# A change to a kernel

A Trainium2 kernel in raw Bass. Each change is traced through the code before it is run; then its result is given, and at the end why.

## The inputs

From the reference program:

~~~python
D_MODEL = 1024
BATCH = 1
SEQ = 256
DEPTH = 2
HEAD_DIM = 64
D_MIX = D_MODEL
NSA_HEADS = (D_MIX // 2) // HEAD_DIM
NSA_KV_HEADS = 2
NSA_GROUP = NSA_HEADS // NSA_KV_HEADS
CMP_LEN = 32
CMP_STRIDE = 16
CMP_HIDDEN = 256
SLC_BLOCK = 64
SLC_TOPK = 16
WINDOW = 512
WIN_BLOCK = 128
SEL_QBLOCK = 64
N_BRANCH = 3
CONV_CH = D_MIX // 4
CONV_K = 31
RET_HEADS = (D_MIX // 4) // HEAD_DIM
RET_CHUNK = 128
ROPE_BASE = 10000.0
D_FF = ((8 * D_MODEL // 3 + 255) // 256) * 256
N_EXPERTS = 8
TOP_K = 2
MOE_BLOCK = 256
NSA_Q_W = NSA_HEADS * HEAD_DIM
NSA_KV_W = NSA_KV_HEADS * HEAD_DIM
NSA_GATE_W = NSA_HEADS * N_BRANCH
RET_W = RET_HEADS * HEAD_DIM
IN_SPLITS = (NSA_Q_W, NSA_KV_W, NSA_KV_W, NSA_KV_W, NSA_KV_W, NSA_KV_W, NSA_KV_W, NSA_GATE_W, 2 * CONV_CH, RET_W, RET_W, RET_W, RET_W)
D_IN = NSA_Q_W + 6 * NSA_KV_W + NSA_GATE_W + 2 * CONV_CH + 4 * RET_W
NEG_INF = -1e30
FORCE_SCORE = 1e9
EPS = 1e-6
kernel_name = 'hybrid_nsa_conformer_retention_moe'
def setup_inputs(seed: int = 0) -> dict:
    key = jax.random.key(seed)
    ks = jax.random.split(key, 20)
    L = DEPTH
    ND = (DEPTH + 1) // 2
    NM = DEPTH // 2
    nrm = lambda k, shape, s: jax.random.normal(k, shape, jnp.float32) * s
    return {
        'x': nrm(ks[0], (BATCH, SEQ, D_MODEL), 1.0),
        'ln_attn': 1.0 + nrm(ks[1], (L, D_MODEL), 0.1),
        'w_in': nrm(ks[2], (L, D_MODEL, D_IN), D_MODEL ** -0.5),
        'cmp_pe': nrm(ks[3], (L, 2, CMP_LEN, HEAD_DIM), 0.1),
        'cmp_w1': nrm(ks[4], (L, 2, CMP_LEN * HEAD_DIM, CMP_HIDDEN), (CMP_LEN * HEAD_DIM) ** -0.5),
        'cmp_w2': nrm(ks[5], (L, 2, CMP_HIDDEN, HEAD_DIM), CMP_HIDDEN ** -0.5),
        'conv_w': nrm(ks[6], (L, CONV_K, CONV_CH), CONV_K ** -0.5),
        'conv_b': nrm(ks[7], (L, CONV_CH), 0.02),
        'conv_ln_g': 1.0 + nrm(ks[8], (L, CONV_CH), 0.1),
        'conv_ln_b': nrm(ks[9], (L, CONV_CH), 0.02),
        'conv_pw': nrm(ks[10], (L, CONV_CH, CONV_CH), CONV_CH ** -0.5),
        'ret_gn': 1.0 + nrm(ks[11], (L, RET_W), 0.1),
        'w_out': nrm(ks[12], (L, D_MIX, D_MODEL), D_MIX ** -0.5),
        'ln_ffn': 1.0 + nrm(ks[13], (L, D_MODEL), 0.1),
        'ffn_w13': nrm(ks[14], (ND, D_MODEL, 2 * D_FF), D_MODEL ** -0.5),
        'ffn_w2': nrm(ks[15], (ND, D_FF, D_MODEL), D_FF ** -0.5),
        'router': nrm(ks[16], (NM, D_MODEL, N_EXPERTS), D_MODEL ** -0.5),
        'moe_w13': nrm(ks[17], (NM, N_EXPERTS, D_MODEL, 2 * D_FF), D_MODEL ** -0.5),
        'moe_w2': nrm(ks[18], (NM, N_EXPERTS, D_FF, D_MODEL), D_FF ** -0.5),
        'ln_final': 1.0 + nrm(ks[19], (D_MODEL,), 0.1),
    }
def setup_inputs(seed=0):
    import zlib
    import numpy as np
    out = dict(_drawn_inputs(seed))
    spreads = {}
    factors = {'conv_ln_b': 3.084}
    for name, (base, spread) in spreads.items():
        noise = np.random.default_rng([zlib.crc32(name.encode()), seed]).standard_normal(out[name].shape)
        drawn = base * np.exp(spread * noise) if base else spread * noise
        out[name] = __import__('jax').numpy.asarray(drawn.astype(out[name].dtype))
    for name, factor in factors.items():
        out[name] = (out[name] * factor).astype(out[name].dtype)
    return out
~~~

## The kernel

This version passes the check below. Parts that the changes do not touch are left out, as marked.

~~~python
from contextlib import ExitStack
import numpy as np
import concourse.bass as bass
from concourse import mybir
F32 = mybir.dt.float32
F32R = mybir.dt.float32r
I32 = mybir.dt.int32
ALU = mybir.AluOpType
ACT = mybir.ActivationFunctionType
AX = mybir.AxisListType
P = 128
D = 1024
T = 256
NT = T // P
KD = D // P
DEPTH = 2
HD = 64
HEADS = 8
HPG = 4
CMP_STRIDE, CMP_LEN, CMP_HID = 16, 32, 256
NBLK = T // CMP_STRIDE - CMP_LEN // CMP_STRIDE + 1
CB = 16
CONV_CH, CONV_K = 256, 31
NC = CONV_CH // P
RET_HEADS = 4
D_FF = 2816
FC = 256
STEPS = D_FF // FC
EXPERTS = 8
SCALE = HD ** -0.5
NEG = -1e30
EPS, LN_EPS = 1e-6, 1e-5
ARENA = 22330
SLOTS = 3
SLOT = 6144
FFN_ITEM = KD * 2 * FC + (FC // P) * D
MIX_ITEMS = (KD * 768, KD * 768, KD * 536, KD * 768, 16 * CMP_HID + 2 * P, 16 * CMP_HID + 2 * HD + 2 * CONV_CH,
             KD * 512, KD * 512)
MIX_OFF = [sum(MIX_ITEMS[:n]) * P for n in range(len(MIX_ITEMS) + 1)]
MIX_FILLS = [len([m for m in range(len(MIX_ITEMS)) if m % SLOTS == s]) for s in range(SLOTS)]
FFN_FILLS = [len([m for m in range(STEPS) if m % SLOTS == s]) for s in range(SLOTS)]
CONSTS = {}
CONST_COLS = 0
for _name, _n in (("ident", P), ("causal", P), ("cmp_add", NT * CB), ("cmp_keep", NT * CB), ("head_block", HEADS),
                  ("cos", NT * HD), ("sin", NT * HD), ("decay", RET_HEADS * T), ("before", P), ("ones", P),
                  ("slot", NT * P), ("earlier", EXPERTS * EXPERTS)):
    CONSTS[_name] = (CONST_COLS, _n)
    CONST_COLS += _n
PARAMS = {}
PARAM_COLS = 0
# ... lines 51 to 54 left out
UNITS = [(br, g, i, c, n) for br in range(2) for g in range(2) for i, c, n in ((0, 0, 4), (1, 0, 2), (1, 2, 2))]
CONV_PARTS = 8
MIXER = (
# ... lines 58 to 67 left out
PSUM_GROUPS = {"norm": 4, "q": 1, "ks": 1, "score": 1, "kcv": 1, "cg": 1, "ca": 1, "probT": 1, "vsw": 1, "pv": 1,
# ... lines 69 to 71 left out
BANKS = 8
LAST_READ = (("ks", 0, 0), ("ca", 0, 0), ("rqk", 1, 0), ("rvg", 1, 0), ("cmpkv", 0, 0), ("conv_pw", 0, 0),
             ("out", 0, 1), ("out", 1, 1))
LAST_STEP = [max(j for j in range(STEPS) if j % SLOTS == s) for s in range(SLOTS)]
LAST_ITEM = [max(m for m in range(len(MIX_ITEMS)) if m % SLOTS == s) for s in range(SLOTS)]
GROUP = {}
# ... lines 78 to 83 left out
def spread(ap, axis, n):
    u = ap.unsqueeze(axis)
    shape = list(u.shape)
    shape[axis] = n
    return u.broadcast_to(shape)
def hybrid_trunk_kernel(nc, x_in, consts_in, params_in, mix_in, ffn_in, moe_in, router_in, final_in, out):
    with ExitStack() as ctx:
        def sb(name, shape, dt=F32):
            return ctx.enter_context(nc.sbuf_tensor(name, shape, dt))
        def sem(name):
            return ctx.enter_context(nc.semaphore(name))
        ps = ctx.enter_context(nc.psum_tensor("ps", [P, BANKS, 512], F32))
# ... lines 96 to 105 left out
        def arena_of():
            at = [0]
            def view(name, shape):
                n = int(np.prod(shape[1:]))
                v = arena[:, at[0]:at[0] + n]
                at[0] += n
                assert at[0] <= ARENA, (name, at[0])
                dims = " ".join(f"a{i}" for i in range(1, len(shape)))
                return v.rearrange(f"p ({dims}) -> p {dims}", **{f"a{i}": shape[i] for i in range(1, len(shape))})
            return view
# ... lines 116 to 167 left out
        cnt = ffn("cnt", [P, EXPERTS])
        cmx = ffn("cmx", [P, 1])
        over = sb("over", [P, 1], I32)
        pick = ffn("pick", [P, NT, P])
        spill = ffn("spill", [P, NT, P])
        spillT = ffn("spillT", [P, T])
        xeT = ffn("xeT", [P, KD, P])
        ye = ffn("ye", [P, 2, 512])
        res = xn
        bank_full = [sem(f"bank_full{b}") for b in range(BANKS)]
        bank_free = [sem(f"bank_free{b}") for b in range(BANKS)]
        slot_full = [sem(f"slot_full{s}") for s in range(SLOTS)]
        s_in = sem("s_in")
        s_x = sem("s_x")
        s_zero = sem("s_zero")
        s_ss = sem("s_ss")
        s_ms = sem("s_ms")
        s_root = sem("s_root")
        s_xn = sem("s_xn")
        s_amax = sem("s_amax")
        s_exp = sem("s_exp")
        s_cs2 = sem("s_cs2")
        s_cexp = sem("s_cexp")
        s_cprob = sem("s_cprob")
        s_conv = sem("s_conv")
        s_cvar = sem("s_cvar")
        s_croot = sem("s_croot")
        s_cln = sem("s_cln")
        s_rvar = sem("s_rvar")
        s_rroot = sem("s_rroot")
        s_ret = sem("s_ret")
        s_osum = sem("s_osum")
        v_done = sem("v_done")
        a_done = sem("a_done")
        s_up = sem("s_up")
        s_silu = sem("s_silu")
        s_gated = sem("s_gated")
        s_gtp = sem("s_gtp")
        s_gT = sem("s_gT")
        s_down = sem("s_down")
        s_dense = sem("s_dense")
        s_logit = sem("s_logit")
        s_lcopy = sem("s_lcopy")
        s_m1 = sem("s_m1")
        s_rexp = sem("s_rexp")
        s_sel = sem("s_sel")
        s_rankp = sem("s_rankp")
        s_over = sem("s_over")
        s_pick = sem("s_pick")
        s_spill = sem("s_spill")
        s_gather = sem("s_gather")
        s_xeT = sem("s_xeT")
        s_spt = sem("s_spt")
        s_sptc = sem("s_sptc")
        s_ye = sem("s_ye")
        s_scat = sem("s_scat")
        s_xadd = sem("s_xadd")
        s_res = sem("s_res")
        s_out = sem("s_out")
        def const(name, n=None):
            a, w = CONSTS[name]
            return cst[:, a:a + (n or w)]
        def param(l, name):
            a, w = PARAMS[name]
            return par[:, l, a:a + w]
        ident = const("ident")
        INPUTS = 5
        def bank(l, stage, k=0, j=0):
            return ps[:, GROUP[(l, stage, k, j)][0], :]
        def full(eng, l, stage, k=0, j=0):
            b, n = GROUP[(l, stage, k, j)]
            eng.wait_ge(bank_full[b], n)
        def freed(eng, l, stage, k=0, j=0):
            b, n = GROUP[(l, stage, k, j)]
            eng.wait_ge(bank_free[b], n)
        def is_full(ins, l, stage, k=0, j=0):
            ins.then_inc(bank_full[GROUP[(l, stage, k, j)][0]], 1)
        def is_free(ins, l, stage, k=0, j=0):
            ins.then_inc(bank_free[GROUP[(l, stage, k, j)][0]], 1)
        def mix_fill(l, m):
            s = m % SLOTS
            return l * (MIX_FILLS[s] + FFN_FILLS[s]) + m // SLOTS + 1
        def ffn_base(l, s):
            return l * (MIX_FILLS[s] + FFN_FILLS[s]) + MIX_FILLS[s]
        def item(m):
            return ring[:, m % SLOTS, 0:MIX_ITEMS[m]]
        block = ctx.enter_context(nc.Block())
        @block.sync
        def _(sp):
            sp.dma_start(x[:], x_in.rearrange("(i p) d -> p i d", p=P)).then_inc(s_x, 16)
            sp.dma_start(cst[:], consts_in).then_inc(s_in, 16)
            sp.dma_start(par[:], params_in).then_inc(s_in, 16)
            def ffn_items(l, u0, tiles, src):
                for j in range(STEPS):
                    s = j % SLOTS
                    if j >= SLOTS:
                        sp.wait_ge(s_down, u0 + tiles * (j - SLOTS + 1))
                    else:
                        full(sp, l, *LAST_READ[LAST_ITEM[s]])
                        if l:
                            sp.wait_ge(s_down, u0 - STEPS + LAST_STEP[s] + 1)
                    sp.dma_start(ring[:, s, :], src(j)).then_inc(slot_full[s], 16)
            for l in range(DEPTH):
                for m, n in enumerate(MIX_ITEMS):
                    s = m % SLOTS
                    if m >= SLOTS:
                        full(sp, l, *LAST_READ[m - SLOTS])
                    elif l:
                        sp.wait_ge(s_down, NT * (LAST_STEP[s] + 1))
                    src = mix_in[l, MIX_OFF[m]:MIX_OFF[m + 1]].rearrange("(p n) -> p n", p=P)
                    sp.dma_start(item(m), src).then_inc(slot_full[s], 16)
                    if l == 0 and m == 1:
                        sp.dma_start(router[:], router_in).then_inc(s_in, 16)
                        sp.dma_start(gfin[:], final_in).then_inc(s_in, 16)
                if l == 0:
                    ffn_items(0, 0, NT, lambda j: ffn_in[j])
                else:
                    with sp.Fori(0, EXPERTS) as e:
                        ffn_items(1, NT * STEPS + e * STEPS, 1, lambda j: moe_in[e * STEPS + j])
            sp.wait_ge(s_over, 1)
            more = sp.value_load(over[0:1, 0:1], min_val=0, max_val=1)
            with sp.If(more > 0):
                with sp.Fori(0, EXPERTS) as e:
                    ffn_items(1, NT * STEPS + (EXPERTS + e) * STEPS, 1, lambda j: moe_in[e * STEPS + j])
            for i in range(NT):
                sp.wait_ge(s_res, i + 1)
                sp.dma_start(out[i * P:(i + 1) * P, :], res[:, i, :]).then_inc(s_out, 16)
            sp.wait_ge(s_out, NT * 16)
        @block.tensor
        def _(pe):
            def mm(o, lhsT, rhs, first, last):
                return nc.tensor.matmul(o, lhsT, rhs, start=first, stop=last, skip_group_check=True)
            def flip(o, a):
                return nc.tensor.transpose(o, a, ident)
            def begin(l, stage, k=0, j=0):
                b, n = GROUP[(l, stage, k, j)]
                if n > 1:
                    pe.wait_ge(bank_free[b], n - 1)
                return ps[:, b, :]
            def landed(l, m):
                pe.wait_ge(slot_full[m % SLOTS], 16 * mix_fill(l, m))
            def width_major(o, m, width, col):
                w = item(m).rearrange("p (k n) -> p k n", k=KD)
                for k in range(KD):
                    last = mm(o, w[:, k, col:col + P], hT[:, k, :], k == 0, k == KD - 1)
                return last
            def token_major(o, m, i, col, n):
                w = item(m).rearrange("p (k n) -> p k n", k=KD)
                for k in range(KD):
                    last = mm(o, hT[:, k, i * P:(i + 1) * P], w[:, k, col:col + n], k == 0, k == KD - 1)
                return last
# ... lines 319 to 533 left out
            def up(b, i, s, lhsT, half):
                w = ring[:, s, 0:KD * 2 * FC].rearrange("p (k n) -> p k n", k=KD)
                for k in range(4 * half, 4 * half + 4):
                    last = mm(ps[:, b, :], lhsT[:, k, i * P:(i + 1) * P], w[:, k, :], k == 0, k == KD - 1)
                if half:
                    last.then_inc(s_up, 1)
            def turn(b, u):
                pe.wait_ge(s_gated, u + 1)
                if not isinstance(u, int) or u > 0:
                    pe.wait_ge(s_gT, u)
                for c in range(FC // P):
                    last = flip(ps[:, 3, c * P:(c + 1) * P], gated[:, b, c * P:(c + 1) * P])
                last.then_inc(s_gtp, 1)
            def down(b, u, s, y0, first, final):
                pe.wait_ge(s_gT, u + 1)
                w = ring[:, s, KD * 2 * FC:].rearrange("p (c n) -> p c n", c=FC // P)
                for c in range(FC // P):
                    for n in range(2):
                        last = mm(ps[:, y0 + n, :], gT[:, b, c, :], w[:, c, n * 512:(n + 1) * 512],
                                  first and c == 0, final and c == FC // P - 1)
                last.then_inc(s_down, 1)
            def steps(tiles, lhsT, u0, base, before_sums=None):
                def unit(j, g, i):
                    v = j * tiles + i
                    u = u0 + v + g * (SLOTS * tiles)
                    if i == 0:
                        pe.wait_ge(slot_full[j % SLOTS], 16 * (base[j % SLOTS] + (j // SLOTS + 1) + g))
                    if not isinstance(u, int) or u > 1:
                        pe.wait_ge(s_gated, u - 1)
                    up(v % 3, i, j % SLOTS, lhsT, 0)
                    if v:
                        turn((v - 1) % 3, u - 1)
                    up(v % 3, i, j % SLOTS, lhsT, 1)
                    if v == 1 and before_sums is not None:
                        before_sums()
                    if v:
                        jp, ip = divmod(v - 1, tiles)
                        down((v - 1) % 3, u - 1, jp % SLOTS, 4 + 2 * ip, jp == 0, False)
                for j in range(2):
                    for i in range(tiles):
                        unit(j, 0, i)
                with pe.Fori(0, (STEPS - 2) // SLOTS) as g:
                    for j in range(2, 2 + SLOTS):
                        for i in range(tiles):
                            unit(j, g, i)
            def last_down(tiles, u0):
                v = tiles * STEPS - 1
                turn(v % 3, u0 + v)
                down(v % 3, u0 + v, (STEPS - 1) % SLOTS, 4 + 2 * (tiles - 1), False, True)
            def dense():
                for q in range(4):
                    freed(pe, 0, "norm", 1, q)
                steps(NT, hT, 0, [ffn_base(0, s) for s in range(SLOTS)])
                last_down(NT, 0)
            def gather(n):
                pe.wait_ge(s_pick, n + 1)
                for half in range(2):
                    for q in range(4):
                        c = 4 * half + q
                        for i in range(NT):
                            last = mm(ps[:, 6 + half, q * P:(q + 1) * P], xn[:, i, c * P:(c + 1) * P],
                                      pick[:, i, :], i == 0, i == NT - 1)
                    last.then_inc(s_gather, 1)
            def experts(rnd):
                n0 = rnd * (EXPERTS + 1)
                if rnd:
                    pe.wait_ge(s_xadd, 4 * EXPERTS)
                gather(n0)
                with pe.Fori(0, EXPERTS) as e:
                    ex = e + rnd * EXPERTS
                    ue = NT * STEPS + ex * STEPS
                    pe.wait_ge(s_xeT, 2 * (n0 + e) + 2)
                    steps(1, xeT, ue, [ffn_base(1, s) + FFN_FILLS[s] * ex for s in range(SLOTS)],
                          lambda: pe.wait_ge(s_ye, 2 * ex))
                    pe.wait_ge(s_xadd, 4 * ex)
                    gather(n0 + e + 1)
                    last_down(1, ue)
                    pe.wait_ge(s_spill, ex + 1)
                    pe.wait_ge(s_gT, ue + STEPS)
                    for i in range(NT):
                        last = flip(ps[:, 3, i * P:(i + 1) * P], spill[:, i, :])
                    last.then_inc(s_spt, 1)
                    pe.wait_ge(s_sptc, ex + 1)
                    pe.wait_ge(s_xeT, 2 * (n0 + e) + 4)
                    for i in range(NT):
                        for n in range(2):
                            if i == 0:
                                pe.wait_ge(s_ye, 2 * ex + (n + 1))
                            else:
                                pe.wait_ge(s_xadd, 4 * ex + (n + 1))
                            mm(ps[:, 6 + n, :], spillT[:, i * P:(i + 1) * P], ye[:, n, :], True, True)\
                                .then_inc(s_scat, 1)
            pe.wait_ge(s_in, INPUTS * 16 - 16)
            mixer(0)
            dense()
            mixer(1)
            for q in range(4):
                freed(pe, 1, "norm", 1, q)
            for i in range(NT):
                for k in range(KD):
                    last = mm(ps[:, 0, i * EXPERTS:(i + 1) * EXPERTS], hT[:, k, i * P:(i + 1) * P], router[:, k, :],
                              k == 0, k == KD - 1)
            last.then_inc(s_logit, 1)
            pe.wait_ge(s_sel, 1)
            n = EXPERTS + 1
            mm(ps[:, 1, 0:n], const("before"), sel[:, 0, :], True, True)
            mm(ps[:, 1, n:2 * n], const("before"), sel[:, 1, :], True, False)
            mm(ps[:, 1, n:2 * n], const("ones"), sel[:, 0, :], False, True)
            mm(ps[:, 1, 2 * n:3 * n], const("ones"), sel[:, 0, :], True, False)
            mm(ps[:, 1, 2 * n:3 * n], const("ones"), sel[:, 1, :], False, True).then_inc(s_rankp, 1)
            pe.wait_ge(s_over, 1)
            experts(0)
            more = pe.value_load(over[0:1, 0:1], min_val=0, max_val=1)
            with pe.If(more > 0):
                experts(1)
        @block.scalar
        def _(act):
            A = nc.scalar.activation
            def rms_squares(n):
                for i in range(NT):
                    A(xn[:, i, :], x[:, i, :], ACT.Square, accum_out=stat[:, 0, i:i + 1]).then_inc(s_ss, 1)
                act.wait_ge(s_ms, n + 1)
                A(stat[:, 2, :], stat[:, 1, :], ACT.Sqrt).then_inc(s_root, 1)
            def mixer(l):
                for stage, k in MIXER:
                    if stage == "norm":
                        if k == 0 and l == 0:
                            act.wait_ge(s_x, 16)
                        elif k == 0:
                            act.wait_ge(s_dense, 4)
                        else:
                            for q in range(4):
                                freed(act, l, "out", q // 2, q % 2)
                        rms_squares(2 * l + k)
                    elif stage == "q":
                        full(act, l, stage, k)
                        is_free(A(qT[:, 2 * k:2 * k + 2, :], bank(l, stage, k).rearrange("p (c t) -> p c t", c=2),
                                  ACT.Copy), l, stage, k)
                    elif stage == "cg":
                        full(act, l, stage)
                        is_free(A(sig[:], bank(l, stage).rearrange("p (c t) -> p c t", c=NC), ACT.Sigmoid), l, stage)
                    elif stage == "vsw":
                        full(act, l, stage)
                        is_free(A(vv[:].rearrange("p i b g d -> p (i b g d)"), bank(l, stage), ACT.Copy), l, stage)
                    elif stage == "rvg":
                        full(act, l, stage, k)
                        o = bank(l, stage, k)
# ... lines 681 to 739 left out
                                     bias=b[:, c:c + 1], scale=g[:, c:c + 1])
                        is_free(last, l, stage)
                    elif stage == "attn_sum":
                        full(act, l, stage, k)
                        is_free(A(catT[:, 0:4, k * P:(k + 1) * P],
                                  bank(l, stage, k).rearrange("p (q t) -> p q t", q=4), ACT.Copy), l, stage, k)
                    elif stage in ("conv_pw", "retcat"):
                        full(act, l, stage)
                        m = 4 if stage == "conv_pw" else 6
                        is_free(A(catT[:, m:m + 2, :], bank(l, stage).rearrange("p (q t) -> p q t", q=2), ACT.Copy),
                                l, stage)
            def turned(b, u):
                if not isinstance(u, int) or u > 1:
                    act.wait_ge(s_down, u - 1)
                act.wait_ge(s_gtp, u + 1)
                A(gT[:, b, :, :], ps[:, 3, 0:FC].rearrange("p (c t) -> p c t", c=FC // P), ACT.Copy)\
                    .then_inc(s_gT, 1)
            def steps(tiles, u0):
                def unit(j, g, i):
                    v = j * tiles + i
                    u = u0 + v + g * (SLOTS * tiles)
                    if v:
                        turned((v - 1) % 3, u - 1)
                    if not isinstance(u, int) or u > 1:
                        act.wait_ge(s_gated, u - 1)
                    act.wait_ge(s_up, u + 1)
                    A(silu[:, v % 3, :], ps[:, v % 3, 0:FC], ACT.Silu).then_inc(s_silu, 1)
                for j in range(2):
                    for i in range(tiles):
                        unit(j, 0, i)
                with act.Fori(0, (STEPS - 2) // SLOTS) as g:
                    for j in range(2, 2 + SLOTS):
                        for i in range(tiles):
                            unit(j, g, i)
            def dense():
                steps(NT, 0)
                turned((NT * STEPS - 1) % 3, NT * STEPS - 1)
            def experts(rnd):
                n0 = rnd * (EXPERTS + 1)
                def picked(n):
                    for half in range(2):
                        act.wait_ge(s_gather, 2 * n + (half + 1))
                        for q in range(4):
                            c = 4 * half + q
                            last = A(xeT[:, c, :], ps[:, 6 + half, q * P:(q + 1) * P], ACT.Copy,
                                     scale=param(1, "ln_ffn")[:, c:c + 1])
                        last.then_inc(s_xeT, 1)
                picked(n0)
                with act.Fori(0, EXPERTS) as e:
                    ex = e + rnd * EXPERTS
                    ue = NT * STEPS + ex * STEPS
                    steps(1, ue)
                    picked(n0 + e + 1)
                    turned((STEPS - 1) % 3, ue + STEPS - 1)
                    act.wait_ge(s_spt, ex + 1)
                    A(spillT[:], ps[:, 3, 0:T], ACT.Copy).then_inc(s_sptc, 1)
                    act.wait_ge(s_down, ue + STEPS)
                    if rnd:
                        act.wait_ge(s_scat, 4 * EXPERTS)
                    act.wait_ge(s_scat, 4 * ex)
                    A(ye[:, 0, :], ps[:, 4, :], ACT.Copy).then_inc(s_ye, 1)
                    A(ye[:, 1, :], ps[:, 5, :], ACT.Copy).then_inc(s_ye, 1)
            act.wait_ge(s_in, INPUTS * 16 - 16)
            mixer(0)
            dense()
            mixer(1)
            act.wait_ge(s_m1, 2)
            A(rwork[:, 1, :, :], rwork[:, 0, :, :], ACT.Exp).then_inc(s_rexp, 1)
            act.wait_ge(s_over, 1)
            experts(0)
            more = act.value_load(over[0:1, 0:1], min_val=0, max_val=1)
            with act.If(more > 0):
                experts(1)
            act.wait_ge(s_xadd, 4 * EXPERTS)
            rms_squares(2 * DEPTH)
        @block.vector
        def _(dve):
            V = nc.vector
            made = [0]
            def link(ins):
                made[0] += 1
                ins.then_inc(v_done, 1)
                dve.wait_ge(v_done, made[0])
            def rms_apply(n, gain=None):
                dve.wait_ge(s_ss, NT * (n + 1))
                V.tensor_scalar(stat[:, 1, :], stat[:, 0, :], 1.0 / D, EPS, ALU.mult, ALU.add).then_inc(s_ms, 1)
                dve.wait_ge(s_root, n + 1)
                link(V.reciprocal(stat[:, 3, :], stat[:, 2, :]))
                if gain is None:
                    for i in range(NT):
                        V.tensor_scalar(xn[:, i, :], x[:, i, :], stat[:, 3, i:i + 1], None, ALU.mult)\
                            .then_inc(s_xn, 1)
                else:
                    for i in range(NT):
                        V.scalar_tensor_tensor(out=res[:, i, :], in0=x[:, i, :], scalar=stat[:, 3, i:i + 1],
                                               in1=gain, op0=ALU.mult, op1=ALU.mult).then_inc(s_res, 1)
            def conv_part(l, part):
                w = param(l, "conv_w").rearrange("p (c k) -> p c k", c=NC)
                b = param(l, "conv_b")
                taps = range(part * CONV_K // CONV_PARTS, (part + 1) * CONV_K // CONV_PARTS)
                for k in taps:
                    for c in range(NC):
                        win = hc[:, c, k:k + T]
                        o = cacc[:, (CONV_K - 1 - k) % 2, c, :]
                        if k == 0:
                            ins = V.tensor_scalar(o, win, w[:, c, 0:1], b[:, c:c + 1], ALU.mult, ALU.add)
                        else:
                            ins = V.scalar_tensor_tensor(out=o, in0=win, scalar=w[:, c, k:k + 1],
                                                         in1=cacc[:, (CONV_K - k) % 2, c, :], op0=ALU.mult,
                                                         op1=ALU.add)
                    if k == CONV_K - 1:
                        ins.then_inc(s_conv, 1)
                    else:
                        link(ins)
            def mixer(l):
                for stage, k in MIXER:
                    if stage == "norm":
                        rms_apply(2 * l + k)
                        gain = param(l, "ln_attn" if k == 0 else "ln_ffn")
                        for q in range(4):
                            i, half = divmod(q, 2)
                            full(dve, l, stage, k, q)
                            is_free(V.tensor_tensor(hT[:, 4 * half:4 * half + 4, i * P:(i + 1) * P],
                                                    bank(l, stage, k, q).rearrange("p (c t) -> p c t", c=4),
                                                    spread(gain[:, 4 * half:4 * half + 4], 2, P), ALU.mult),
                                    l, stage, k, q)
                    elif stage == "ks":
                        full(dve, l, stage)
# ... lines 868 to 890 left out
                    elif stage == "score":
# ... lines 892 to 894 left out
                        link(V.tensor_reduce(amax[:, k, 0:n], bank(l, stage, k).rearrange("p (n k) -> p n k", n=n),
                                             AX.X, ALU.max))
                        V.tensor_scalar(nmax[:, k, 0:n], amax[:, k, 0:n], -SCALE, None, ALU.mult)\
                            .then_inc(s_amax, 1)
                    elif stage == "pv":
# ... lines 900 to 971 left out
                    elif stage == "retnorm":
# ... lines 973 to 975 left out
                        link(V.tensor_reduce(st[:, 0, :], r3, AX.X, ALU.add))
                        link(V.tensor_scalar(st[:, 1, :], st[:, 0, :], 1.0 / HD, None, ALU.mult))
                        link(V.tensor_tensor(r3, r3, spread(st[:, 1, :], 2, HD), ALU.subtract))
                        link(V.tensor_tensor(q3, r3, r3, ALU.mult))
# ... lines 980 to 991 left out
                    elif stage == "convT":
                        full(dve, l, stage)
                        link(V.tensor_reduce(clst[:, 0, :], bank(l, stage).rearrange("p (i c) -> p i c", i=NT), AX.X,
                                             ALU.add))
                        link(V.tensor_scalar(clst[:, 1, :], clst[:, 0, :], 1.0 / CONV_CH, None, ALU.mult))
                        is_free(V.tensor_tensor(cln[:], bank(l, stage).rearrange("p (i c) -> p i c", i=NT),
                                                spread(clst[:, 1, :], 2, CONV_CH), ALU.subtract), l, stage)
# ... lines 999 to 1018 left out
                            is_free(V.tensor_tensor(xs, bank(l, stage, k, i), xs, ALU.add), l, stage, k, i)
            def steps(tiles, u0):
                def unit(j, g, i):
                    v = j * tiles + i
                    u = u0 + v + g * (SLOTS * tiles)
                    if not isinstance(u, int) or u > 1:
                        dve.wait_ge(s_gtp, u - 1)
                    dve.wait_ge(s_silu, u + 1)
                    V.tensor_tensor(gated[:, v % 3, :], ps[:, v % 3, FC:2 * FC], silu[:, v % 3, :], ALU.mult)\
                        .then_inc(s_gated, 1)
                for j in range(2):
                    for i in range(tiles):
                        unit(j, 0, i)
                with dve.Fori(0, (STEPS - 2) // SLOTS) as g:
                    for j in range(2, 2 + SLOTS):
                        for i in range(tiles):
                            unit(j, g, i)
            def dense():
                steps(NT, 0)
                dve.wait_ge(s_down, NT * STEPS)
                for i in range(NT):
                    for n in range(2):
                        xs = x[:, i, n * 512:(n + 1) * 512]
                        V.tensor_tensor(xs, ps[:, 4 + 2 * i + n, :], xs, ALU.add).then_inc(s_dense, 1)
            def routing():
                dve.wait_ge(s_logit, 1)
                lg = logit
                V.memset(sel[:], 0.0)
                V.memset(gate[:], 0.0)
                link(V.tensor_copy(lg[:], ps[:, 0, 0:NT * EXPERTS].rearrange("p (i e) -> p i e", i=NT)))
                tie = const("earlier").rearrange("p (e f) -> p e f", e=EXPERTS)
                for i in range(NT):
                    mine, other = spread(lg[:, i, :], 2, EXPERTS), spread(lg[:, i, :], 1, EXPERTS)
                    V.tensor_tensor(rcmp[:, 0, i, :, :], other, mine, ALU.is_gt)
                    link(V.tensor_tensor(rcmp[:, 1, i, :, :], other, mine, ALU.is_equal))
                    link(V.tensor_tensor(rcmp[:, 2, i, :, :], rcmp[:, 1, i, :, :], tie, ALU.mult))
                    link(V.tensor_tensor(rcmp[:, 0, i, :, :], rcmp[:, 0, i, :, :], rcmp[:, 2, i, :, :], ALU.add))
                link(V.tensor_reduce(rwork[:, 3, :, :], rcmp[:, 0, :, :, :], AX.X, ALU.add))
                link(V.tensor_reduce(rmax[:, 0, :], lg[:], AX.X, ALU.max))
                V.tensor_scalar(sel[:, :, 0:EXPERTS], rwork[:, 3, :, :], 1.5, None, ALU.is_lt).then_inc(s_sel, 1)
                for i in range(NT):
                    V.tensor_scalar(rwork[:, 0, i, :], lg[:, i, :], rmax[:, 0, i:i + 1], None, ALU.subtract)\
                        .then_inc(s_m1, 1)
                dve.wait_ge(s_sel, 1)
                dve.wait_ge(s_rexp, 1)
                link(V.tensor_tensor(rwork[:, 2, :, :], rwork[:, 1, :, :], sel[:, :, 0:EXPERTS], ALU.mult))
                link(V.tensor_reduce(rmax[:, 1, :], rwork[:, 2, :, :], AX.X, ALU.add))
                link(V.reciprocal(rmax[:, 0, :], rmax[:, 1, :]))
                link(V.tensor_tensor(gate[:, :, 0:EXPERTS], rwork[:, 2, :, :], spread(rmax[:, 0, :], 2, EXPERTS),
                                     ALU.mult))
                dve.wait_ge(s_rankp, 1)
                n = EXPERTS + 1
                V.tensor_copy(rank[:], ps[:, 1, 0:2 * n].rearrange("p (i e) -> p i e", i=NT))
                link(V.tensor_reduce(cmx[:], ps[:, 1, 2 * n:2 * n + EXPERTS], AX.X, ALU.max))
                V.tensor_scalar(over[:], cmx[:], P + 0.5, None, ALU.is_gt).then_inc(s_over, 1)
                dve.wait_ge(s_over, 1)
            def experts(rnd):
                n0 = rnd * (EXPERTS + 1)
                slots = const("slot").rearrange("p (r s) -> p r s", r=NT)[:, rnd, :]
                def picks(dst, by, e, done):
                    for i in range(NT):
                        last = V.tensor_scalar(dst[:, i, :], slots, rank[:, i, bass.ds(e, 1)], by[:, i, bass.ds(e, 1)],
                                               ALU.is_equal, ALU.mult)
                    last.then_inc(done, 1)
                if rnd:
                    dve.wait_ge(s_gather, 2 * n0)
                picks(pick, sel, 0, s_pick)
                with dve.Fori(0, EXPERTS) as e:
                    ex = e + rnd * EXPERTS
                    dve.wait_ge(s_gather, 2 * (n0 + e) + 2)
                    picks(pick, sel, e + 1, s_pick)
                    dve.wait_ge(s_spt, ex)
                    picks(spill, gate, e, s_spill)
                    steps(1, NT * STEPS + ex * STEPS)
                    for i in range(NT):
                        for n in range(2):
                            dve.wait_ge(s_scat, 4 * ex + (2 * i + n + 1))
                            xs = x[:, i, n * 512:(n + 1) * 512]
                            V.tensor_tensor(xs, ps[:, 6 + n, :], xs, ALU.add).then_inc(s_xadd, 1)
            V.memset(hc[:], 0.0)
            link(V.memset(blocks[:], 0.0))
            dve.wait_ge(s_in, INPUTS * 16 - 16)
            mixer(0)
            dense()
            mixer(1)
            routing()
            experts(0)
            more = dve.value_load(over[0:1, 0:1], min_val=0, max_val=1)
            with dve.If(more > 0):
                experts(1)
            rms_apply(2 * DEPTH, gain=gfin[:])
        @block.gpsimd
        def _(pool):
            pass
def _constants():
    c = np.zeros((P, CONST_COLS), np.float32)
    def put(name, v):
        a, n = CONSTS[name]
        c[:, a:a + n] = np.asarray(v, np.float32).reshape(P, n)
    p = np.arange(P)
    put("ident", np.eye(P))
    put("causal", np.where(p[None, :] <= p[:, None], 0.0, NEG))
    tok = p[:, None, None] + P * np.arange(NT)[None, :, None]
    blk = np.arange(CB)[None, None, :]
    seen = (blk * CMP_STRIDE + CMP_LEN - 1 <= tok) & (blk < NBLK)
    put("cmp_add", np.where(seen, 0.0, NEG))
    put("cmp_keep", seen)
    put("head_block", p[:, None] // CB == np.arange(HEADS)[None, :])
    half = HD // 2
    inv = np.float32(10000.0) ** (-np.arange(half, dtype=np.float32) / np.float32(half))
    ang = (tok.astype(np.float32) * inv[None, None, :]).astype(np.float32)
    put("cos", np.concatenate([np.cos(ang), np.cos(ang)], -1))
    put("sin", np.concatenate([-np.sin(ang), np.sin(ang)], -1))
    lg = np.log1p(-np.exp2(-5.0 - np.arange(RET_HEADS)))
    rel = np.arange(T)[None, None, :] - p[:, None, None]
    put("decay", np.where(rel >= 0, np.exp(np.maximum(rel, 0) * lg[None, :, None]) * SCALE, 0.0))
    put("before", p[:, None] < p[None, :])
    put("ones", np.ones((P, P)))
    put("slot", np.broadcast_to(np.arange(NT * P)[None, :], (P, NT * P)))
    e = np.arange(EXPERTS)
    put("earlier", np.broadcast_to((e[None, :] < e[:, None])[None], (P, EXPERTS, EXPERTS)))
    return c
def _by_partition(w, k):
    return w.reshape(k, P, -1).transpose(1, 0, 2)
def _layout(a):
    f = {n: np.asarray(v) for n, v in a.items()}
    q = [np.r_[c * HD:(c + 1) * HD, (4 + c) * HD:(5 + c) * HD] for c in range(HPG)]
    at = lambda s, n: np.arange(s, s + n)
    kc, vc, ks, vs, kw, vw = (at(512 + n * 128, 128) for n in range(6))
    gl, conv = at(1280, 24), at(1304, 512)
    rq, rk, rv, rg = (at(1816 + n * 256, 256) for n in range(4))
    cols = [np.concatenate(q + [ks, kw]), np.concatenate([kc, vc, conv]), np.concatenate([vs, vw, gl, rk]),
            np.concatenate([rq, rv, rg])]
    mix, params = [], []
    for l in range(DEPTH):
        parts = [_by_partition(f["w_in"][l][:, c], KD) for c in cols]
        w1 = [_by_partition(f["cmp_w1"][l, v], 16) for v in range(2)]
        w2 = [_by_partition(f["cmp_w2"][l, v], 2) for v in range(2)]
        pw = _by_partition(f["conv_pw"][l], NC)
        flat = lambda *z: np.concatenate([y.reshape(P, -1) for y in z], axis=1)
        parts.append(flat(w1[0], np.concatenate([w2[0], w2[0]], axis=2)))
        parts.append(flat(w1[1], w2[1], pw))
        wo = _by_partition(f["w_out"][l], KD)
        parts += [wo[:, :, :512], wo[:, :, 512:]]
        mix.append(np.concatenate([np.ascontiguousarray(z).reshape(-1) for z in parts]))
        wide = lambda v: v.reshape(-1, P).T
        pe = f["cmp_pe"][l].reshape(2, 16, P).transpose(2, 0, 1).reshape(P, 32)
        cw = f["conv_w"][l].T.reshape(NC, P, CONV_K).transpose(1, 0, 2).reshape(P, -1)
        params.append(np.concatenate([
            wide(f["ln_attn"][l]), wide(f["ln_ffn"][l]), pe, cw, wide(f["conv_b"][l]), wide(f["conv_ln_g"][l]),
            wide(f["conv_ln_b"][l]), np.broadcast_to(f["ret_gn"][l][None], (P, RET_HEADS * HD))], axis=1))
    def ffn(w13, w2):
        n = w13.shape[0]
        up = w13.reshape(n, KD, P, 2, STEPS, FC).transpose(0, 4, 2, 1, 3, 5).reshape(n, STEPS, P, -1)
        down = w2.reshape(n, STEPS, FC // P, P, D).transpose(0, 1, 3, 2, 4).reshape(n, STEPS, P, -1)
        return np.concatenate([up, down], axis=3).reshape(n * STEPS, P, FFN_ITEM)
    c = np.ascontiguousarray
    return {
        "x_in": c(f["x"].reshape(T, D)), "consts_in": _constants(), "params_in": c(np.stack(params, axis=1)),
        "mix_in": c(np.stack(mix)), "ffn_in": ffn(f["ffn_w13"], f["ffn_w2"]), "moe_in": ffn(f["moe_w13"][0], f["moe_w2"][0]),
        "router_in": c(_by_partition(f["router"][0], KD)), "final_in": c(np.broadcast_to(f["ln_final"][None], (P, D))),
    }
_ORDER = ["x_in", "consts_in", "params_in", "mix_in", "ffn_in", "moe_in", "router_in", "final_in"]
def kernel(**inputs):
    import concourse.bacc as _bacc
    from concourse.bass_utils import run_bass_kernel_spmd as _run
    nc = _bacc.Bacc("TRN2", target_bir_lowering=False, num_devices=1)
    arrays = _layout(inputs)
    args = [nc.dram_tensor(n, arrays[n].shape, F32, kind="ExternalInput").ap() for n in _ORDER]
    args.append(nc.dram_tensor("out_0", (T, D), F32, kind="ExternalOutput").ap())
    hybrid_trunk_kernel(nc, *args)
    r = _run(nc, [arrays], core_ids=[0])
    return r.results[0]["out_0"].reshape(1, T, D)
~~~

## The check

Each version is built for the chip and then run in the instruction-level simulator with its race detector on. The run must end, and the outputs must be finite and agree with the reference within bounds. A version can fail by a data race, a semaphore race, a deadlock, NaN or inf, wrong values, a read of memory that it has not written, or a refusal by the build. The simulator fills memory that was never written with NaN and refuses most reads of bytes that still belong to an earlier tile.

## Change 1, to the kernel above

~~~diff
--- before.py
+++ after.py
@@ -222,6 +222,7 @@
         s_ye = sem("s_ye")
         s_scat = sem("s_scat")
         s_xadd = sem("s_xadd")
+        s_last = sem("s_last")
         s_res = sem("s_res")
         s_out = sem("s_out")
         def const(name, n=None):
@@ -231,7 +232,7 @@
             a, w = PARAMS[name]
             return par[:, l, a:a + w]
         ident = const("ident")
-        INPUTS = 5
+        INPUTS = 4
         def bank(l, stage, k=0, j=0):
             return ps[:, GROUP[(l, stage, k, j)][0], :]
         def full(eng, l, stage, k=0, j=0):
@@ -597,15 +598,15 @@
             def experts(rnd):
                 n0 = rnd * (EXPERTS + 1)
                 if rnd:
-                    pe.wait_ge(s_xadd, 4 * EXPERTS)
+                    pe.wait_ge(s_xadd, 4 * EXPERTS + 1)
                 gather(n0)
                 with pe.Fori(0, EXPERTS) as e:
                     ex = e + rnd * EXPERTS
                     ue = NT * STEPS + ex * STEPS
                     pe.wait_ge(s_xeT, 2 * (n0 + e) + 2)
                     steps(1, xeT, ue, [ffn_base(1, s) + FFN_FILLS[s] * ex for s in range(SLOTS)],
-                          lambda: pe.wait_ge(s_ye, 2 * ex))
-                    pe.wait_ge(s_xadd, 4 * ex)
+                          lambda: pe.wait_ge(s_ye, 2 * ex + 1))
+                    pe.wait_ge(s_xadd, 4 * ex + 1)
                     gather(n0 + e + 1)
                     last_down(1, ue)
                     pe.wait_ge(s_spill, ex + 1)
@@ -618,12 +619,14 @@
                     for i in range(NT):
                         for n in range(2):
                             if i == 0:
-                                pe.wait_ge(s_ye, 2 * ex + (n + 1))
+                                pe.wait_ge(s_ye, 2 * ex + (n + 2))
                             else:
-                                pe.wait_ge(s_xadd, 4 * ex + (n + 1))
+                                pe.wait_ge(s_xadd, 4 * ex + (n + 2))
                             mm(ps[:, 6 + n, :], spillT[:, i * P:(i + 1) * P], ye[:, n, :], True, True)\
                                 .then_inc(s_scat, 1)
-            pe.wait_ge(s_in, INPUTS * 16 - 16)
+            for s in (s_scat, s_spt):
+                pe.nop().then_inc(s, 1)
+            pe.wait_ge(s_in, INPUTS * 16)
             mixer(0)
             dense()
             mixer(1)
@@ -791,15 +794,14 @@
                     steps(1, ue)
                     picked(n0 + e + 1)
                     turned((STEPS - 1) % 3, ue + STEPS - 1)
-                    act.wait_ge(s_spt, ex + 1)
+                    act.wait_ge(s_spt, ex + 2)
                     A(spillT[:], ps[:, 3, 0:T], ACT.Copy).then_inc(s_sptc, 1)
                     act.wait_ge(s_down, ue + STEPS)
-                    if rnd:
-                        act.wait_ge(s_scat, 4 * EXPERTS)
-                    act.wait_ge(s_scat, 4 * ex)
+                    act.wait_ge(s_scat, 4 * ex + 1)
                     A(ye[:, 0, :], ps[:, 4, :], ACT.Copy).then_inc(s_ye, 1)
                     A(ye[:, 1, :], ps[:, 5, :], ACT.Copy).then_inc(s_ye, 1)
-            act.wait_ge(s_in, INPUTS * 16 - 16)
+            act.nop().then_inc(s_ye, 1)
+            act.wait_ge(s_in, INPUTS * 16)
             mixer(0)
             dense()
             mixer(1)
@@ -810,7 +812,7 @@
             more = act.value_load(over[0:1, 0:1], min_val=0, max_val=1)
             with act.If(more > 0):
                 experts(1)
-            act.wait_ge(s_xadd, 4 * EXPERTS)
+            act.wait_ge(s_last, 1)
             rms_squares(2 * DEPTH)
         @block.vector
         def _(dve):
@@ -1070,7 +1072,7 @@
                 n = EXPERTS + 1
                 V.tensor_copy(rank[:], ps[:, 1, 0:2 * n].rearrange("p (i e) -> p i e", i=NT))
                 link(V.tensor_reduce(cmx[:], ps[:, 1, 2 * n:2 * n + EXPERTS], AX.X, ALU.max))
-                V.tensor_scalar(over[:], cmx[:], P + 0.5, None, ALU.is_gt).then_inc(s_over, 1)
+                V.tensor_scalar(over[:], cmx[:], 63.5, None, ALU.is_gt).then_inc(s_over, 1)
                 dve.wait_ge(s_over, 1)
             def experts(rnd):
                 n0 = rnd * (EXPERTS + 1)
@@ -1087,17 +1089,18 @@
                     ex = e + rnd * EXPERTS
                     dve.wait_ge(s_gather, 2 * (n0 + e) + 2)
                     picks(pick, sel, e + 1, s_pick)
-                    dve.wait_ge(s_spt, ex)
+                    dve.wait_ge(s_spt, ex + 1)
                     picks(spill, gate, e, s_spill)
                     steps(1, NT * STEPS + ex * STEPS)
                     for i in range(NT):
                         for n in range(2):
-                            dve.wait_ge(s_scat, 4 * ex + (2 * i + n + 1))
+                            dve.wait_ge(s_scat, 4 * ex + (2 * i + n + 2))
                             xs = x[:, i, n * 512:(n + 1) * 512]
                             V.tensor_tensor(xs, ps[:, 6 + n, :], xs, ALU.add).then_inc(s_xadd, 1)
+            dve.nop().then_inc(s_xadd, 1)
             V.memset(hc[:], 0.0)
             link(V.memset(blocks[:], 0.0))
-            dve.wait_ge(s_in, INPUTS * 16 - 16)
+            dve.wait_ge(s_in, INPUTS * 16)
             mixer(0)
             dense()
             mixer(1)
@@ -1106,6 +1109,7 @@
             more = dve.value_load(over[0:1, 0:1], min_val=0, max_val=1)
             with dve.If(more > 0):
                 experts(1)
+            dve.nop().then_inc(s_last, 1)
             rms_apply(2 * DEPTH, gain=gfin[:])
         @block.gpsimd
         def _(pool):
@@ -1134,7 +1138,7 @@
     put("decay", np.where(rel >= 0, np.exp(np.maximum(rel, 0) * lg[None, :, None]) * SCALE, 0.0))
     put("before", p[:, None] < p[None, :])
     put("ones", np.ones((P, P)))
-    put("slot", np.broadcast_to(np.arange(NT * P)[None, :], (P, NT * P)))
+    put("slot", np.broadcast_to(np.concatenate([np.arange(64),-np.ones(64),np.arange(64,192)])[None, :], (P, NT * P)))
     e = np.arange(EXPERTS)
     put("earlier", np.broadcast_to((e[None, :] < e[:, None])[None], (P, EXPERTS, EXPERTS)))
     return c
~~~

### Trace

1. The hunks, in order.
 - New semaphore `s_last`.
 - `INPUTS` 5 to 4; every `s_in` wait drops its `- 16`.
 - PE waits on `s_xadd` and `s_ye` each rise by one (banks 4 to 7).
 - PE gets two `nop`s that increment `s_scat` and `s_spt`.
 - ACT: `s_spt` wait becomes `ex + 2`; the two `s_scat` waits become `4 * ex + 1`; a `nop` increments `s_ye`.
 - ACT: the last wait becomes `s_last` >= 1 (guards `x`, `xn`).
 - DVE: the `over` threshold goes from 128.5 to 63.5.
 - DVE: `s_spt` and `s_scat` waits rise by one; a `nop` increments `s_xadd`; a `nop` after the `If` increments `s_last`.
 - Constant `slot`: 0..63, 64 times -1, then 64..191.

2. `s_in`. The increments are `cst`, `par`, `router`, `gfin`: four of 16, so 64. The old wait was 5*16-16 = 64 and the new one is 4*16 = 64. Nothing moves.

3. Does the new threshold change which path runs? The counts come from `const("ones")` times `sel`, 256 tokens with two picks each over 8 experts: 512 in all, a mean of exactly 64. The maximum is therefore at least 64, above 63.5. `over` is 1 on any input without ties that lose picks, and `earlier` breaks ties. So `experts(1)` runs always, on all four queues that load `over`.

4. Are tokens lost or doubled? `picks` forms `(slot == rank) * by`. Round 0 takes ranks 0..63; the -1 columns match no rank, since ranks are counts from 0. Round 1 takes `[:, 1, :]`, ranks 64..191. The concatenation has 64+64+128 = 256 columns = NT*P, so `put` accepts it. An expert with more than 192 tokens would lose some; with a mean of 64 over random tokens that is not expected. Empty slots gather zeros, and silu(0)*0 = 0.

5. The pre-counted semaphores, first trip (`ex` = 0). `s_ye` is 1 from ACT's `nop`: `before_sums` waits 1, met. The first scatter waits n+2 = 2, the nop plus `ye[:, 0]`; n=1 waits 3. `s_xadd` is 1 from DVE: the gather waits 1; scatter i=1 waits 2 and 3, which are the adds of i=0, n=0 and n=1. `s_scat` is 1 from PE: ACT waits 1; DVE waits 2,3,4,5 for 2*i+n+2. `s_spt` is 1: DVE waits 1 before `spill`, ACT waits 2 after the flips. `s_sptc`, `s_spill` and `s_xeT` have no pre-count and their waits are unchanged. All match.

6. A middle trip, `ex` = 4. Before it `s_ye` = 9, `s_xadd` = 17, `s_scat` = 17, `s_spt` = 5. The waits are 2*4+1 = 9, 17, 17, and DVE `s_spt` 5. Each means that the previous expert has made all its increments of that semaphore. PE flips give `s_spt` 6 = `ex + 2`. These agree.

7. Round 1 start, `ex` = 8, n0 = 9. PE waits `s_xadd` 33 = 1 + 32. DVE waits `s_gather` 18: nine gathers of two, then its pick makes `s_pick` 10, which `gather(9)` waits for. ACT picks lift `s_xeT` from 18 to 20 = 2*9+2. `before_sums` waits 17 = 1+16. No cycle: DVE's pick needs only completed gathers, and PE's gather needs that pick.

8. Could the removed `if rnd: act.wait_ge(s_scat, 4 * EXPERTS)` leave `ye` open? At `ex` = 8 the remaining wait is 4*8+1 = 33, which is the nop plus all 32 scatters of round 0. The remaining wait covers it.

9. Ring in round 1. SP has u0 = 22+88 = 110. For j=0 it waits `s_down` 110-11+9+1 = 109, the count after the last expert's step 9, the last reader of slot 0. PE's fill count is the base plus `FFN_FILLS[s] * 8` and onward, in the order SP issues. Banks 0 to 2: unit 110 waits `s_gated` 109, i.e. unit 108, which had v=9 and bank 0. Unit 111 waits 110, freeing bank 1. These close.

10. Last trip, `ex` = 15. Scatter reaches `s_scat` 65; DVE waits 62..65 and makes `s_xadd` 65. The dummy gather at column 8 uses zero `sel`; n0+e+1 = 17 and `s_pick` reaches 18. It closes.

11. The opening `nop`s stand before any engine work on their queue, or have no data behind them; they signal only that nothing is yet pending. Firing early harms nothing. Increments of each of these semaphores come from one engine.

12. What orders the final norm after the last adds? On DVE: `V.tensor_tensor(xs, ps[:, 6 + n, :], xs, ALU.add).then_inc(s_xadd, 1)`, then the loop end, the `If` end, and `dve.nop().then_inc(s_last, 1)`. No DVE wait on `s_xadd` stands between; the value load precedes the `If`. ACT then does `act.wait_ge(s_last, 1)` and `rms_squares`, which reads `x[:, i, :]`. The deleted wait was the only ACT wait on `s_xadd` there.

13. Does the nop imply that the add has completed? The Trainium skill's PSUM page says that a nop is a sequencer instruction, which waits only for earlier instructions to be dispatched, so its increment can fire while the engine is still working; a trailing nop is not a completion signal. The VectorE page likewise counts a `NOP` as handled by the sequencer alone. So `s_last` does not order the write of `x[:, 1, 512:1024]` before ACT's read of it.

14. Can another chain close it? ACT's last waits in round 1 are `s_down` and `s_scat` 61, both before the final adds. DVE's last add starts after `s_scat` 65; at that point ACT may already be parked on `s_last`. PE waits `s_xadd` only up to 4*15+3 = 63, the two adds of i=0, and ACT takes nothing from PE after that. DVE's own later reads of `x` in `rms_apply` follow `s_ss` and `s_root`, which come from ACT and so inherit the same gap. Nothing closes it.

15. How wide is it in time? The last add covers 512 fp32 columns; ACT squares i=0 first, so stale values may never be seen in i=1. The overlap may thus leave the numbers right, but the accesses stay unordered. Whether the simulator's detector treats this `nop` as sequencer-only or as in-order behind the add is not shown by any printed line.

16. Weighing. Counts, capacity and the forced second round hold up. The one fault is the unordered final read of `x`, met once at the end, on a path that always runs. The forecast is a data race on `x` between DVE's last add and ACT's Square (or DVE's own final read), with a pass left open if the builder's nop travels down the engine queue in order.

Verdict before the run: it fails with a data race (chance of passing: 42 in 100).

### Result

The version failed with a data race.

~~~text
RaceCondition: Single-core race (core 0)
READ(x) without proper synchronization with prior op WRITE(x) which is DVE instruction #778, but this READ is only synchronized with DVE instructions through #777.
Prior Instruction I-4323 : DVE TensorTensor wait:S[s_scat]>=R[DVE_tmp_4320] out=[dt.float32@x_set+1024:[[2048, 128], [1, 512]]] in=[dt.float32@ps_set+3072:[[4096, 128], [1, 512]], dt.float32@x_set+1024:[[2048, 128], [1, 512]]] op=AluOpType.add  update:S[s_xadd]++1
Current Instruction I-3138 : ACT Activation out=[dt.float32@xn_set+1024:[[2048, 128], [1, 1024]], dt.float32@stat_set+1:[[8, 128], [1, 1]]] in=[dt.float32@x_set+1024:[[2048, 128], [1, 1024]], 0, 1, 0] func=ActivationFunctionType.Square  update:S[s_ss]++1
~~~

## Trying a fix

Step 13 found this fault: DVE #778 is the last add, the WRITE of `x` at `x_set+1024`. `dve.nop().then_inc(s_last, 1)` orders ACT's Square behind #777 only. One repair is to make DVE wait on the adds' own `s_xadd` before that nop.

~~~diff
--- before.py
+++ after.py
@@ -1108,6 +1108,8 @@
             experts(0)
             more = dve.value_load(over[0:1, 0:1], min_val=0, max_val=1)
+            dve.wait_ge(s_xadd, 4 * EXPERTS + 1)
             with dve.If(more > 0):
                 experts(1)
+                dve.wait_ge(s_xadd, 8 * EXPERTS + 1)
             dve.nop().then_inc(s_last, 1)
             rms_apply(2 * DEPTH, gain=gfin[:])
~~~

Round 0 leaves `s_xadd` at 1 + 32 = 33 and round 1 at 1 + 64 = 65, so both waits are reachable, and on either branch the nop follows completed adds. DVE's later reads of `x` inherit the order through `s_ss`. All earlier increments come from DVE itself, so no cycle or uncounted increment arises. What remains is whether the check carries the wait's order through the nop, or a hidden value error from the new slot split. Chance of passing: 89 in 100.

The patched version passed the check.

The pass confirms the order that both waits on `s_xadd` supply together; neither was run alone, nor was the patched version on a chip. It cures the fault. "DVE #778 is the last add" is false: `x_set+1024` with `ps_set+3072` is i = 1, n = 0, the last but one. By step 3 the `If` is always taken, so the wait for 65 alone orders the final read. The wait for 33 is spare, and it keeps round 1's picks from overlapping round 0's last adds. ACT could instead wait for `s_xadd` at 65.

## Why change 1 failed

The rule is the Trainium skill's, on its PSUM page: a nop's increment follows dispatch of earlier work, not its completion. Before the change, where the second round was skipped, `act.wait_ge(s_xadd, 4 * EXPERTS)` protected the read of `x`, since it waited on increments that the adds themselves make on completion. Its count of 32 is met by round 0 alone, so it would not cover the adds of a second round, which the new threshold always runs.

A chip is exposed too: by that page the increment can fire mid-add, though no run on a chip is shown.

The trace in hindsight. The forecast before the run was right. Steps 12 to 14 decided it: the trailing nop, the skill page's statement about it, and the search for another chain for ACT's read. Steps 12 and 13 hold, and so does step 14 for ACT's read. Step 14 is false where it says that DVE's own later reads share the gap, and step 16 repeats it: before those reads DVE waits, through `link`, for its `reciprocal`, which stands behind the adds in a strict first-in, first-out queue. The result settles step 15's open doubt: the detector does not take the nop as ordered behind the add. Step 13 followed the add into `x[:, 1, 512:1024]`, while the message names `x[:, 1, 0:512]`, which is uncovered in the same way. The pass of the patched version shows that the waits for 33 and 65 are both met, and bears out on the check's input the forced second round with its new `slot` ranks. It does not show that every input keeps each expert within the 192 tokens of step 4.

To carry over. When a wait on a compute instruction's own semaphore is replaced by a semaphore raised from a trailing nop, check that something else orders the reader behind that instruction's completion, such as a wait by the nop's engine on its completion increment before the nop, or a wait by the reader itself; the nop alone vouches only for dispatch. Check too that the awaited count covers the last round that can run.
